# A change to a kernel

A Trainium2 kernel in raw Bass. Each change is traced through the code before it is run; then its result is given, and at the end why.

## The inputs

From the reference program:

~~~python
D_MODEL = 1024
BATCH = 1
SEQ = 256
DEPTH = 2
GRID_W = 64
CTX_LEN = 256
N_MIXERS = 2
N_SUB = 3
D_FF = 2816
MACARON_W = 0.5
NORM_EPS = 1e-6
GDN_DK = 128
GDN_DV = 128
GDN_HEADS = D_MODEL // GDN_DV
GDN_CONV = 5
GDN_CHUNK = 64
GDN_IN = 4 * D_MODEL + 4 * GDN_HEADS
DIFF_HD = 64
DIFF_VD = 2 * DIFF_HD
DIFF_HEADS = D_MODEL // DIFF_VD
DIFF_IN = 3 * D_MODEL
Q_BLOCK = 128
ROPE_BASE = 10000.0
N_GDN = (DEPTH + 1) // 2
N_DIFF = DEPTH // 2
kernel_name = 'hybrid_gdn_diffattn_macaron_dit'
F32 = jnp.float32
_drawn_inputs = setup_inputs
def setup_inputs(seed: int = 0) -> dict:
    key = jax.random.key(seed)
    ks = jax.random.split(key, 24)
    nrm = jax.random.normal
    D = D_MODEL
    dt = jnp.exp(jax.random.uniform(ks[12], (N_GDN, 2, GDN_HEADS), F32, math.log(1e-3), math.log(1e-1)))
    return {
        'x': nrm(ks[0], (BATCH, SEQ, D), F32),
        'c': nrm(ks[1], (BATCH, D), F32),
        'ctx': nrm(ks[2], (BATCH, CTX_LEN, D), F32),
        'c_ctx': nrm(ks[3], (D,), F32),
        'w_mod': nrm(ks[4], (DEPTH, D, N_SUB * 3 * D), F32) * (0.5 * D ** -0.5),
        'b_mod': nrm(ks[5], (DEPTH, N_SUB * 3 * D), F32) * 0.02,
        'norm_pre': 1.0 + 0.02 * nrm(ks[6], (DEPTH, N_SUB, D), F32),
        'norm_post': 1.0 + 0.02 * nrm(ks[7], (DEPTH, N_SUB, D), F32),
        'ffn_w_in': nrm(ks[8], (DEPTH, 2, D, 2 * D_FF), F32) * D ** -0.5,
        'ffn_w_out': nrm(ks[9], (DEPTH, 2, D_FF, D), F32) * D_FF ** -0.5,
        'gdn_w_in': nrm(ks[10], (N_GDN, D, GDN_IN), F32) * D ** -0.5,
        'gdn_conv': nrm(ks[11], (N_GDN, GDN_CONV, 3 * D), F32) * GDN_CONV ** -0.5,
        'gdn_A_log': jnp.log(jax.random.uniform(ks[13], (N_GDN, 2, GDN_HEADS), F32, 1.0, 16.0)),
        'gdn_dt_bias': dt + jnp.log(-jnp.expm1(-dt)),
        'gdn_o_gain': 1.0 + 0.02 * nrm(ks[14], (N_GDN, GDN_DV), F32),
        'gdn_w_out': nrm(ks[15], (N_GDN, D, D), F32) * D ** -0.5,
        'diff_w_in': nrm(ks[16], (N_DIFF, D, DIFF_IN), F32) * D ** -0.5,
        'diff_lambda': nrm(ks[17], (N_DIFF, 4, DIFF_HD), F32) * 0.1,
        'diff_subln': 1.0 + 0.02 * nrm(ks[18], (N_DIFF, DIFF_VD), F32),
        'diff_w_out': nrm(ks[19], (N_DIFF, D, D), F32) * D ** -0.5,
    }
def setup_inputs(seed=0):
    import zlib
    import numpy as np
    out = dict(_drawn_inputs(seed))
    spreads = {}
    factors = {'norm_pre': 4.066,
     'norm_post': 5.508,
     'gdn_o_gain': 8.0,
     'diff_lambda': 5.719,
     'diff_subln': 8.0}
    for name, (base, spread) in spreads.items():
        noise = np.random.default_rng([zlib.crc32(name.encode()), seed]).standard_normal(out[name].shape)
        drawn = base * np.exp(spread * noise) if base else spread * noise
        out[name] = __import__('jax').numpy.asarray(drawn.astype(out[name].dtype))
    for name, factor in factors.items():
        out[name] = (out[name] * factor).astype(out[name].dtype)
    return out
~~~

## The kernel

This version passes the check below. Parts that the changes do not touch are left out, as marked.

~~~python
import math
from contextlib import ExitStack, contextmanager
import numpy as np
import concourse.bass as bass
from concourse import mybir
F32 = mybir.dt.float32
ALU = mybir.AluOpType
ACT = mybir.ActivationFunctionType
AX_X = mybir.AxisListType.X
ds = bass.ds
P = 128
D = 1024
KC = D // P
LAT = 256
CTX = 256
TOK = CTX + LAT
DFF = 2816
FC = DFF // P
DEPTH = 2
NSUB = 3
HEADS = 8
TAPS = 5
PAD = TAPS // 2
GRID_W = 64
HALF = 64
NC = TOK // P
# ... lines 27 to 38 left out
SUBS = [("ffn", 0, 0), ("gdn", 0, 1), ("ffn", 0, 2), ("ffn", 1, 0), ("diff", 1, 1), ("ffn", 1, 2)]
# ... lines 40 to 52 left out
def constant_blocks():
# ... lines 54 to 71 left out
    half = HALF // 2
# ... lines 73 to 81 left out
    at, places = 0, {}
# ... lines 83 to 86 left out
class Steps:
    def __init__(self, eng, sem):
        self.eng, self.sem, self.n, self.i, self.stride = eng, sem, 0, None, 0
# ... lines 90 to 93 left out
    def link(self, ins):
        self.eng.wait_ge(self.sem, self.did(ins))
    @contextmanager
    def loop(self, count, stride):
        with self.eng.Fori(0, count) as i:
            before = self.n
            self.i, self.stride = i, stride
            yield i
            assert self.n - before == stride, (self.n - before, stride)
        self.i, self.n = None, before + count * stride
SEMAPHORES = """
# ... lines 105 to 111 left out
 out_squared ssq_added post_sum post_rooted post_recip post_root y_scaled
 x_squared x_summed pre_sum pre_rooted pre_recip pre_root h_scaled h_ready
# ... lines 114 to 120 stand in the diff
 v_turned v_scaled k_turned k_copied v_fixed
 ks_done r_done w_done vs_done vo_done s_done s_updated o_done o_scaled o_turned
# ... lines 123 to 127 left out
def hybrid_backbone(nc, x, c, ctx_in, c_ctx, w_mod, b_mod, norm_pre, norm_post, ffn_w_in, ffn_w_out,
# ... lines 129 to 139 left out
    with ExitStack() as ctx:
        def sb(name, shape):
            return ctx.enter_context(nc.sbuf_tensor(name, shape, F32))
        S = {name: ctx.enter_context(nc.semaphore(name)) for name in SEMAPHORES}
        w_landed = [ctx.enter_context(nc.semaphore(f"w_landed{i}")) for i in range(SLOTS)]
        m_landed = [ctx.enter_context(nc.semaphore(f"m_landed{i}")) for i in range(MSLOTS)]
        bank = ctx.enter_context(nc.psum_tensor("bank", [P, 8, 512], F32))
        cst = sb("cst", [P, n_const])
        xs = sb("xs", [P, KC, TOK])
        hs = sb("hs", [P, KC, TOK])
        big = sb("big", [P, 4 * KC, TOK])
# ... lines 151 to 160 left out
        pack = sb("pack", [P, 7, NC * 2 * HEADS])
        lam_row = sb("lam_row", [P, 4 * HALF])
        alog = sb("alog", [P, 2 * HEADS])
        dtb = sb("dtb", [P, 2 * HEADS])
        eps_col = sb("eps_col", [P, 4])
        ROOM = 7464
        room = sb("room", [P, ROOM])
        class Carver:
            def __init__(self, area, size):
                self.area, self.size, self.at = area, size, 0
            def __call__(self, *shape):
                ap = self.area[:, self.at:self.at + int(np.prod(shape))]
                self.at += int(np.prod(shape))
                assert self.at <= self.size, (self.at, self.size)
                if len(shape) == 2:
                    ap = ap.rearrange("p (a b) -> p a b", a=shape[0])
                return ap
        def k_(name):
            at, n = places[name]
            return cst[:, at:at + n]
        ident, ones = k_("ident"), k_("ones")
        flat_big = big[:, :, :].rearrange("p a b -> p (a b)")
        flat_hs = hs[:, :, :].rearrange("p a b -> p (a b)")
        carve = Carver(room, ROOM)
# ... lines 185 to 193 left out
        carve = Carver(cst[:, 2 * P:2 * P + 8 * LAT], 8 * LAT)
        p1c = [carve(LAT) for _ in range(AHEAD)]
        c11 = [carve(LAT) for _ in range(AHEAD)]
        carve = Carver(flat_big[:, FC * TOK:4 * KC * TOK], (4 * KC - FC) * TOK)
# ... lines 198 to 200 left out
        carve = Carver(room, ROOM)
        convp = carve(2, 2 * (LAT + 2 * PAD))
# ... lines 203 to 233 stand in the diff
        o_sq = ring[:, 0, LEFT:LEFT + TOK]
        carve = Carver(room, ROOM)
# ... lines 236 to 246 left out
        carve = Carver(flat_hs, KC * TOK)
# ... lines 248 to 257 left out
        F_G, F_SUM, F_BETA, F_TAIL, F_TOTAL, F_NEG, F_ROOT = range(7)
# ... lines 259 to 263 left out
        def k_root(h, t):
            return pack[:, F_ROOT, h * NC + t:h * NC + t + 1]
        def q_term(h, t):
            at = HEADS * NC + h * NC + t
            return pack[:, F_ROOT, at:at + 1]
        ch = [slice(t * P, (t + 1) * P) for t in range(NC)]
        n_lev = len(LEVELS)
# ... lines 271 to 277 stand in the diff
        rows_in = flat_big[:, 0:len(ROWS) * P].rearrange("p (a b) -> p a b", a=len(ROWS))
        x_in = flat_big[:, 1024:1024 + NC * D].rearrange("p (t d) -> p t d", t=NC)
        y_out = flat_big[:, 0:2 * D].rearrange("p (t d) -> p t d", t=2)
# ... lines 281 to 283 left out
        conv_col = prm[:, names.index("conv"), :]
        cond_col = prm[:, names.index("cond"), :]
        side = [slice(CTX, TOK), slice(0, CTX)]
        block = ctx.enter_context(nc.Block())
        def slot(s, k, width):
            return ring[:, s % SLOTS, 0:k * width].rearrange("p (k n) -> p k n", k=k)
# ... lines 290 to 300 left out
        def _(sp):
# ... lines 302 to 323 left out
            def load(w, unit, s, k, width, at, rows=P):
                sp.wait_ge(S["unit_started"], unit + 1)
                sp.dma_start(slot(s, k, width), w[:, ds(at, width)].rearrange("(k p) n -> p k n", p=rows)
                             ).then_inc(w_landed[s % SLOTS], 16)
            for n, (kind, l, j) in enumerate(SUBS):
                u = unit0[n]
                if kind == "ffn":
                    w_in, w_out = ffn_w_in[l, j // 2], ffn_w_out[l, j // 2]
# ... lines 332 to 337 left out
                    uo = u + FC
# ... lines 339 to 344 left out
                    if n < 4:
                        for r in range(4):
                            load(w_out, uo + KC + r, uo + KC + r, FC, P, r * P)
# ... lines 348 to 360 stand in the diff
            sp.dma_start(out[0].rearrange("(t p) d -> p t d", p=P), y_out).then_inc(S["out_landed"], 16)
            sp.wait_ge(S["out_landed"], 16)
        @block.gpsimd
        def _(pool):
# ... lines 365 to 371 left out
            def of(sem, n, per, k):
                pool.wait_ge(S[sem], n * per + k)
# ... lines 374 to 377 left out
                nc.gpsimd.tensor_tensor(qk_sq[u % 4], big[:, u, :], big[:, u, :], ALU.mult).then_inc(S["qk_squared"], 1)
            def delta_round(n, g, h, f):
# ... lines 380 to 403 left out
                for d in range(2):
                    of("expg_done", n, 2, d + 1)
                    nc.gpsimd.tensor_tensor(qdec[n % 3][:, d, :], big[:, n, :], qdec[n % 3][:, d, :], ALU.mult
# ... lines 407 to 412 stand in the diff
            def k_fix(n, par):
                nc.gpsimd.tensor_copy(kall[par][:, 0:CTX].unsqueeze(1), big[:, ds(n + KC, 1), 0:CTX]).then_inc(S["k_fixed"], 1)
            def v_fix_rows(n, par):
                nc.gpsimd.tensor_copy(vhead[par], v_rows[:, :, ds(n * P, P)]).then_inc(S["v_fixed"], 1)
            def head_leaves(n):
                of("attn_root", n, 1, 1)
                nc.gpsimd.tensor_tensor(big[:, ds(n + 3 * KC, 1), 0:LAT], oat.unsqueeze(1), rat.unsqueeze(1), ALU.mult
                                        ).then_inc(S["head_closed"], 1)
# ... lines 421 to 434 left out
        def _(pe):
            mm = nc.tensor.matmul
            turn = nc.tensor.transpose
# ... lines 438 to 461 left out
            def unit_wait(unit, s):
                s %= SLOTS
                pe.wait_ge(w_landed[s], (unit - s) * (16 // SLOTS) + 16)
# ... lines 465 to 511 left out
            for n, (kind, l, j) in enumerate(SUBS):
# ... lines 513 to 680 left out
                if n == 5:
# ... lines 682 to 703 left out
                    uo, go = u0 + FC, g0 + 2 * FC
                    def out_group(at, q, v, cols):
                        g = go + q
                        unit = uo + q
# ... lines 708 to 710 left out
                        for k in range(FC):
                            if q == 0 and k >= FC - 2:
                                pe.wait_ge(S["acc_freed"], go + 2 * (k - (FC - 2)) + 2)
                            last = mm(bank[:, g % 4, 0:LAT], w[:, k, :], big[:, k, cols], start=(k == 0), stop=(k == FC - 1))
                            if k == 0:
                                last.then_inc(S["unit_started"], 1)
                        last.then_inc(S["acc_done"], 1)
# ... lines 718 to 758 stand in the diff
                        if n == 1:
# ... lines 760 to 768 left out
                    def gram_pair(n):
                        of("subtracted", n, 2, 2)
                        for t in range(NC):
                            last = mm(bank[:, 6 + t // 2, (t % 2) * 256:(t % 2) * 256 + 256].rearrange("p (a b) -> p a b", a=2),
                                      big[:, n + KC, ch[t]], big[:, n:n + KC + 1:KC, ch[t]], start=True, stop=True)
                        last.then_inc(S["grams"], 1)
                    def spread_blocks(n):
                        of("rows_spread", n, 2, 2)
                        if n > 2:
                            of("head_closed", n - 3, 1, 2)
                        mm(bank[:, 5 - n % 2, :], k_("same"), rows_at, start=True, stop=True).then_inc(S["blocks_done"], 1)
# ... lines 780 to 825 left out
                    def state_keys(h, st):
                        for d in range(2):
                            of("s_updated", h, 6, 2 * (st - 1) + d + 1)
                            mm(bank[:, 2 + d, 0:P], big[:, h + KC, ch[WALK[d][st]]], state[:, d, :], start=True, stop=True
                               ).then_inc(S["ks_done"], 1)
                    def new_values(h, st):
                        for d in range(2):
                            t = WALK[d][st]
# ... lines 834 to 839 stand in the diff
                               r0[:, d, :] if st else big[:, h + 2 * KC, ch[t]], start=True, stop=True).then_inc(S["w_done"], 1)
# ... lines 841 to 864 left out
                    def delta_round(n, g, h, f):
                        if n is not None:
                            spread_decays(n)
                        if g is not None:
                            first_turns(g)
                        for q in range(n_lev):
                            if h is not None and q:
# ... lines 872 to 883 stand in the diff
                                turn_out(f)
# ... lines 885 to 888 left out
                            if h is not None:
# ... lines 890 to 896 stand in the diff
                    def out_group(at, q, v, cols):
                        r = q // 2
                        unit_wait(uo + r, uo + r)
                        group(go + at * KC + q, go + q, slot(uo + r, KC, 256)[:, :, (q % 2) * P:(q % 2 + 1) * P],
                              lambda k: big[:, 2 * KC + k, cols], cols=LAT,
# ... lines 902 to 926 left out
                    def of(sem, n, per, k):
                        pe.wait_ge(S[sem], n * per + k)
# ... lines 929 to 993 left out
        def _(act):
# ... lines 995 to 1033 left out
            for n, (kind, l, j) in enumerate(SUBS):
# ... lines 1035 to 1078 left out
                if n == 5:
                    width, jj0 = LAT, 0
                    def gates(i, r):
                        for jj in range(2):
                            act.wait_ge(S["acc_done"], g0 + i * 4 + jj + 1)
                            act.wait_ge(S["acc_freed"], g0 + i * 4 + 2 * jj + 2)
                            fn(sg[:, jj, 0:width], bank[:, (g0 + jj) % 4, 0:width], ACT.Silu).then_inc(S["silu_done"], 1)
                    nc.scalar.preload_act_table(ACT.Silu)
                    with act.Fori(0, FC // 2) as i:
                        gates(i, 0)
# ... lines 1089 to 1126 stand in the diff
                        of("first_turned", g, 2, 1)
                        fn(tt_[:, 0, :], bank[:, 0, :], ACT.Copy).then_inc(S["first_copied"], 1)
                        of("first_turned", g, 2, 2)
                        fn(yy[g % 2][:, 1, :], bank[:, 1, :], ACT.Copy).then_inc(S["first_copied"], 1)
                    def exp_sums(n):
                        for d in range(2):
                            of("spread_done", n, 2, d + 1)
                            fn(qdec[n % 3][:, d, :], bank[:, 6 + d, :], ACT.Exp).then_inc(S["expg_done"], 1)
                    def decays(n):
                        for d in range(2):
                            of("bounded", n, 2, d + 1)
                            fn(decay[n % 3][:, d, :], decay[n % 3][:, d, :], ACT.Exp).then_inc(S["decays_done"], 1)
# ... lines 1139 to 1171 left out
                    def delta_round(n, g, h, f):
# ... lines 1173 to 1177 left out
                            root_out(f)
# ... lines 1179 to 1184 stand in the diff
                                scale_v(g)
                            if g is not None and q < n_lev - 1:
                                copy_t(g, q)
                            if n is not None and q == 0:
# ... lines 1189 to 1194 stand in the diff
                if kind == "diff":
                    for q in range(KC):
                        g = g0 + q
                        act.wait_ge(S["acc_done"], g + 1)
                        fn(big[:, KC + q, :], bank[:, g % 4, :], ACT.Copy).then_inc(S["acc_freed"], 1)
# ... lines 1200 to 1211 left out
                    def of(sem, n, per, k):
                        act.wait_ge(S[sem], n * per + k)
# ... lines 1214 to 1286 left out
        def _(dve):
# ... lines 1288 to 1398 left out
            for n, (kind, l, j) in enumerate(SUBS):
                g0 = group0[n]
                if n in FAST:
# ... lines 1402 to 1425 left out
                    def pair(j, c, short=False, sums=True, mod=None, mod_layer=0):
# ... lines 1427 to 1432 left out
                        sums = sums and c % 2 == 1
# ... lines 1434 to 1469 left out
                if n == 5:
                    def products(i):
                        for jj in range(2):
                            dve.wait_ge(S["acc_done"], g0 + i * 4 + jj + 3)
                            dve.wait_ge(S["silu_done"], i * 2 + jj + 1)
                            v_.tensor_tensor(big[:, ds(i * 2 + jj, 1), 0:LAT], bank[:, (g0 + 2 + jj) % 4, 0:LAT].unsqueeze(1),
                                             sg[:, jj, 0:LAT].unsqueeze(1), ALU.mult).then_inc(S["acc_freed"], 2)
                    with dve.Fori(0, FC // 2) as i:
                        products(i)
                    go = g0 + 2 * FC
# ... lines 1480 to 1523 stand in the diff
                    v_.memset(lamv[:, 7:8], 0.0).then_inc(S["sums_copied"], 1)
# ... lines 1525 to 1536 stand in the diff
                    def over_chunks(name):
                        return k_(name).unsqueeze(1).to_broadcast([P, NC, P])
                    gram = bank[:, 6:8, :].rearrange("p b f -> p (b f)").rearrange("p (t a c) -> p t a c", t=NC, a=2)
                    def subtract_sums(n):
                        for d in range(2):
                            of("expg_done", n, 2, d + 1)
                            v_.tensor_tensor(chunks(decay[n % 3][:, d, :]), chunks(bank[:, 6 + d, :]),
                                             per_token(F_SUM, d, n), ALU.subtract).then_inc(S["subtracted"], 1)
                    def bound(n):
                        for d in range(2):
                            of("subtracted", n, 2, d + 1)
                            v_.tensor_scalar(decay[n % 3][:, d, :], decay[n % 3][:, d, :], 0.0, None, ALU.min
                                             ).then_inc(S["bounded"], 1)
                    def make_m2(n):
                        of("grams", n, 1, 1)
                        for d in range(2):
                            of("with_beta", n, 2, d + 1)
                            v_.tensor_tensor(chunks(m2t[n % 2][:, d, :]), gram[:, :, 1, :], chunks(m2t[n % 2][:, d, :]), ALU.mult
                                             ).then_inc(S["m2_done"], 1)
                    def make_intra(n):
                        for d in range(2):
                            of("incl_done", n, 2, d + 1)
                            v_.tensor_tensor(chunks(decay[n % 3][:, d, :]), gram[:, :, 0, :], chunks(decay[n % 3][:, d, :]), ALU.mult
                                             ).then_inc(S["intra_done"], 1)
                    place = k_("place").unsqueeze(1).to_broadcast([P, 2 * NC, BASE])
                    def pack_rows(n):
                        for d in range(2):
                            of("below_done", n, 2, d + 1)
                            v_.tensor_reduce(packed[:, d * NC:(d + 1) * NC, :],
                                             below[d].rearrange("p (t k i) -> p t i k", t=NC, k=P // BASE), axis=AX_X, op=ALU.add
                                             ).then_inc(S["row_packed"], 1)
                        of("row_packed", n, 2, 2)
                        v_.tensor_tensor(packed, place, packed, ALU.subtract).then_inc(S["rows_ready"], 1)
                    def solve(n):
                        steps.link(v_.tensor_copy(solved, place))
                        of("blocks_done", n, 1, 1)
                        rows = bank[:, 5 - n % 2, :].rearrange("p (m i j) -> p m i j", m=2 * NC, i=BASE)
                        for i in range(1, BASE):
                            steps.link(v_.tensor_tensor(terms[:, :, 0:i + 1], rows[:, :, i, 0:i + 1], solved[:, :, 0:i + 1], ALU.mult))
                            steps.link(v_.tensor_reduce(solved[:, :, i:i + 1], terms[:, :, 0:i + 1], axis=AX_X, op=ALU.add))
                    def place_base(n, h):
                        for d in range(2):
                            if d == 0 and h is not None:
                                of("w_done", h, 2 * NC, 2 * NC - 1)
                            dst = yy[n % 2][:, 0, :] if d == 0 else tt_[:, 1, :]
                            shape = [P, NC, P // BASE, BASE]
                            v_.tensor_tensor(in_blocks(dst), solved[:, d * NC:(d + 1) * NC, :].unsqueeze(2).to_broadcast(shape),
                                             k_("same").rearrange("p (k i) -> p k i", i=BASE).unsqueeze(1).to_broadcast(shape),
                                             ALU.mult).then_inc(S["base_done"], 1)
# ... lines 1586 to 1601 left out
                    def next_state(h, st):
                        for d in range(2):
# ... lines 1604 to 1606 left out
                            else:
                                of("s_updated", h, 6, 2 * (st - 1) + d + 1)
# ... lines 1609 to 1614 stand in the diff
                                         ).then_inc(S["head_closed"], 1)
                    def delta_round(n, g, h, f):
                        for q in range(n_lev):
# ... lines 1618 to 1628 left out
                            if n is not None and q == 2:
                                make_intra(n)
                                pack_rows(n)
                            if g is not None:
                                update_y(g, q)
                            if f is not None and q == 1:
# ... lines 1635 to 1643 stand in the diff
                    lp = lam_row[:, :].rearrange("p (a b c) -> p a b c", a=2, b=2)
                    steps.link(v_.tensor_tensor(lam_prod[:, :, :], lp[:, :, 0, :], lp[:, :, 1, :], ALU.mult))
                    v_.tensor_reduce(lamv[:, 0:2], lam_prod[:, :, :], axis=AX_X, op=ALU.add).then_inc(S["lam_exp"], 1)
# ... lines 1647 to 1651 left out
                    def of(sem, n, per, k):
                        dve.wait_ge(S[sem], n * per + k)
# ... lines 1654 to 1733 left out
def kernel(**inputs):
# ... lines 1735 to 1740 left out
    for name in _INS:
        a = _np.ascontiguousarray(inputs[name])
        arrays[f"in_{name}"] = a
        args.append(nc.dram_tensor(f"in_{name}", a.shape, _mybir.dt.from_np(a.dtype), kind="ExternalInput").ap())
    consts = _np.concatenate(list(constant_blocks().values()), axis=1)
    arrays["in_consts"] = consts
    args.append(nc.dram_tensor("in_consts", consts.shape, _mybir.dt.from_np(consts.dtype), kind="ExternalInput").ap())
    args.append(nc.dram_tensor("out_0", (1, LAT, D), _mybir.dt.float32, kind="ExternalOutput").ap())
# ... lines 1749 to 1751 left out
~~~

## The check

Each version is built for the chip and then run in the instruction-level simulator with its race detector on. The run must end, and the outputs must be finite and agree with the reference within bounds. A version can fail by a data race, a semaphore race, a deadlock, NaN or inf, wrong values, a read of memory that it has not written, or a refusal by the build. The simulator fills memory that was never written with NaN and refuses most reads of bytes that still belong to an earlier tile.

## Change 1, to the kernel above

~~~diff
--- before.py
+++ after.py
@@ -114,7 +114,7 @@
  act_steps dve_steps
  conv_done
  ab_turned b_sigmoid a_abs a_exp g_ready G_summed G_exp head_closed
- qkv_ready qk_squared qk_summed sums_copied k_root
+ qkv_ready qk_squared qk_summed sums_copied k_root g_fields gate_exp
  spread_done expg_done subtracted bounded decays_done with_beta m2_done incl_done intra_done qdec_done grams
  below_done row_packed rows_ready rows_spread blocks_done base_done
  first_turned first_copied p1_done p1_masked y_done y_updated t_turned t_copied
@@ -203,31 +203,34 @@
         conv_in = convp.rearrange("p a (s t) -> p a s t", s=2)
         convs = carve(2, TOK)
         ab = carve(TOK)
-        gate_t = carve(8, NC * 2 * HEADS)
         qk_sq = [carve(TOK) for _ in range(4)]
-        k_sum = carve(HEADS * NC)
-        k_inv = carve(HEADS * NC)
-        carve = Carver(flat_hs, KC * TOK)
-        yy = [carve(2, TOK), carve(2, TOK)]
-        tt_ = carve(2, TOK)
-        p1m = carve(2, TOK)
         carve = Carver(mring[:, :, :].rearrange("p a b -> p (a b)"), MSLOTS * D)
         m2t = [carve(2, TOK), carve(2, TOK)]
         decay = [carve(2, TOK), carve(2, TOK)]
-        carve = Carver(room, ROOM)
-        decay.append(carve(2, TOK))
-        qdec = [carve(2, TOK), carve(2, TOK), carve(2, TOK)]
-        ktok = [carve(TOK), carve(TOK)]
+        carve = Carver(flat_hs, KC * TOK)
+        yy_late, decay_late, qdec_late = carve(2, TOK), carve(2, TOK), carve(2, TOK)
+        ktok_late = carve(TOK)
         state = carve(2, P)
         r0 = carve(2, P)
+        carve = Carver(room, ROOM)
+        yy = [carve(2, TOK), yy_late]
+        tt_ = carve(2, TOK)
+        p1m = carve(2, TOK)
+        qdec = [carve(2, TOK), carve(2, TOK), qdec_late]
+        decay.append(decay_late)
+        ktok = [carve(TOK), ktok_late]
+        gate_e = [room[:, carve.at:carve.at + TOK], room[:, carve.at + TOK:carve.at + 2 * TOK]]
         vs = carve(2, P)
         vo = carve(2, P)
+        gate_t = room[:, carve.at:carve.at + 8 * NC * 2 * HEADS].rearrange("p (a b) -> p a b", a=8)
         o_tok = carve(TOK)
         packed = carve(2 * NC, BASE)
         solved = carve(2 * NC, BASE)
         terms = carve(2 * NC, BASE)
         ssq_o = carve(NC)
         root_o = carve(NC)
+        k_sum = carve(HEADS * NC)
+        k_inv = carve(HEADS * NC)
         LEFT = KC * 256
         below = [ring[:, 3, LEFT:LEFT + TOK], ring[:, 1, LEFT:LEFT + TOK]]
         rows_at = ring[:, 2, LEFT:LEFT + TOK]
@@ -271,7 +274,7 @@
         def rounds(one_round):
             def head(i):
                 return i if 0 <= i < HEADS else None
-            for i in range(HEADS + 3):
+            for i in range(1, HEADS + 3):
                 one_round(head(i), head(i - 1), head(i - 2), head(i - 3))
         def in_blocks(a):
             return a.rearrange("p (t k i) -> p t k i", t=NC, k=P // BASE)
@@ -348,13 +351,14 @@
                 else:
                     w_in, w_out = (gdn_w_in[0], gdn_w_out[0]) if kind == "gdn" else (diff_w_in[0], diff_w_out[0])
                     parts = [0, D, 2 * D, 3 * D] if kind == "gdn" else [D, 0, 2 * D]
+                    uo = u
                     for i, at in enumerate(parts):
                         for r in range(4):
-                            load(w_in, u + i * 4 + r, u + r, KC, 256, at + r * 256)
-                    uo = u + 4 * len(parts)
-                    if kind == "gdn":
-                        load(w_in, uo, uo, KC, 4 * HEADS, 4 * D)
-                        uo += 1
+                            load(w_in, uo, uo, KC, 256, at + r * 256)
+                            uo += 1
+                        if kind == "gdn" and i == 0:
+                            load(w_in, uo, uo, KC, 4 * HEADS, 4 * D)
+                            uo += 1
                     for r in range(4):
                         load(w_out, uo + r, uo + r, KC, 256, r * 256)
             sp.wait_ge(S["y_copied"], KC)
@@ -407,6 +411,7 @@
                                             ).then_inc(S["qdec_done"], 1)
             pool.wait_ge(S["consts_landed"], 32)
             pool.wait_ge(S["head_closed"], 1)
+            delta_round(0, None, None, None)
             rounds(delta_round)
             pool.wait_ge(S["head_closed"], HEADS + 1)
             mod_loads(1)
@@ -718,41 +723,55 @@
                 if kind != "ffn":
                     first_four()
                 if kind == "gdn":
-                    def in_unit(i, r):
-                        unit_wait(u0 + i * 4 + r, u0 + r)
-                        for jj in range(2):
-                            q = 2 * r + jj
-                            group(g0 + i * 8 + q, g0 + q, slot(u0 + r, KC, 256)[:, :, jj * P:(jj + 1) * P],
-                                  lambda k: hs[:, k, :], starts=(jj == 0))
+                    def in_group(unit, jj, g):
+                        if jj == 0:
+                            unit_wait(unit, unit)
+                        group(g, g, slot(unit, KC, 256)[:, :, jj * P:(jj + 1) * P], lambda k: hs[:, k, :], starts=(jj == 0))
                     def square_sums(u):
                         pe.wait_ge(S["qk_squared"], u + 1)
                         for t in range(NC):
-                            last = mm(bank[:, 7, u * NC + t:u * NC + t + 1], qk_sq[u % 4][:, t * P:(t + 1) * P], ones[:, 0:1],
+                            last = mm(bank[:, 4, u * NC + t:u * NC + t + 1], qk_sq[u % 4][:, t * P:(t + 1) * P], ones[:, 0:1],
                                       start=True, stop=True)
                         last.then_inc(S["qk_summed"], 1)
-                    for r in (2, 3):
-                        in_unit(0, r)
-                    with pe.Fori(1, 3) as it:
-                        for r in range(4):
-                            in_unit(it, r)
-                    for r in range(4):
-                        in_unit(3, r)
-                        for u in range(4 * r, 4 * r + 4):
-                            square_sums(u)
-                    ua, ga = u0 + 16, g0 + 32
+                    for q in range(4, KC):
+                        in_group(u0 + q // 2, q % 2, g0 + q)
+                    ua, ga = u0 + 4, g0 + KC
                     unit_wait(ua, ua)
                     group(ga, ga, slot(ua, KC, 4 * HEADS), lambda k: hs[:, k, :], rows=4 * HEADS, starts=True)
-                    pe.wait_ge(S["acc_freed"], ga + 1 + 4)
-                    for t in range(NC):
-                        last = turn(bank[:, 4, t * 32:(t + 1) * 32], ab[0:32, t * P:(t + 1) * P], ident[0:32, 0:32])
-                    last.then_inc(S["ab_turned"], 1)
                     pe.wait_ge(S["consts_landed"], 32)
-                    pe.wait_ge(S["g_ready"], 1)
-                    for d in range(2):
-                        mm(bank[:, 5, d * 32:(d + 1) * 32].rearrange("p (n h) -> p n h", n=NC), k_(f"incl{d}"),
-                           gate_t[:, 2, :].rearrange("p (n h) -> p n h", n=NC)[:, :, d * HEADS:(d + 1) * HEADS],
-                           start=True, stop=True)
-                    mm(bank[:, 6, 0:64], ones, gate_t[:, 2, :], start=True, stop=True).then_inc(S["G_summed"], 1)
+                    for i in range(2):
+                        for q in range(KC):
+                            in_group(ua + 1 + 4 * i + q // 2, q % 2, ga + 1 + KC * i + q)
+                            square_sums(KC * i + q)
+                            if i == 0 and q == 1:
+                                pe.wait_ge(S["acc_freed"], ga + 1 + 4)
+                                for t in range(NC):
+                                    last = turn(bank[:, 7, t * 32:(t + 1) * 32], ab[0:32, t * P:(t + 1) * P], ident[0:32, 0:32])
+                                last.then_inc(S["ab_turned"], 1)
+                            if i == 0 and q == 5:
+                                pe.wait_ge(S["g_ready"], 1)
+                                for d in range(2):
+                                    mm(bank[:, 5, d * 32:(d + 1) * 32].rearrange("p (n h) -> p n h", n=NC), k_(f"incl{d}"),
+                                       gate_t[:, 2, :].rearrange("p (n h) -> p n h", n=NC)[:, :, d * HEADS:(d + 1) * HEADS],
+                                       start=True, stop=True)
+                                mm(bank[:, 6, 0:64], ones, gate_t[:, 2, :], start=True, stop=True).then_inc(S["G_summed"], 1)
+                    uz, gz = u0 + 13, g0 + 25
+                    def late_gate(i, half):
+                        unit, g = uz + i // 2, gz + i
+                        if half == 0:
+                            if i % 2 == 0:
+                                unit_wait(unit, unit)
+                            pe.wait_ge(S["acc_freed"], g + (2 if i < 6 else 3))
+                        w = slot(unit, KC, 256)[:, :, (i % 2) * P:(i % 2 + 1) * P]
+                        for k in range(4 * half, 4 * half + 4):
+                            last = mm(bank[:, 2 + i % 2, :], w[:, k, :], hs[:, k, :], start=(k == 0), stop=(k == KC - 1),
+                                      skip_group_check=True)
+                            if k == 0 and i % 2 == 0:
+                                last.then_inc(S["unit_started"], 1)
+                        if half:
+                            last.then_inc(S["acc_done"], 1)
+                    def of(sem, n, per, k):
+                        pe.wait_ge(S[sem], n * per + k)
                     def of(sem, n, per, k):
                         pe.wait_ge(S[sem], n * per + k)
                     def spread_decays(n):
@@ -834,6 +853,8 @@
                             if st:
                                 of("r_done", h, 6, 2 * (st - 1) + d + 1)
                             elif d == 0:
+                                if h == 0:
+                                    pe.wait_ge(S["acc_freed"], gz + KC - 1 + 5)
                                 of("v_scaled", h, 1, 1)
                                 of("y_updated", h, 2 * n_lev, 2 * n_lev)
                             mm(bank[:, 2 + d, P:2 * P], yy[h % 2][:, d, ch[t]],
@@ -872,12 +893,16 @@
                                 state_keys(h, q)
                             if g is not None:
                                 level_p1(g, q)
+                            if g == 0:
+                                late_gate(4 + q, 0)
                             if n is not None and q == 3:
                                 spread_blocks(n)
                             if h is not None:
                                 new_values(h, q)
                             if g is not None:
                                 level_y(g, q)
+                            if g == 0:
+                                late_gate(4 + q, 1)
                             if n is not None and q == 0:
                                 gram_pair(n)
                             if f is not None and q == 1:
@@ -890,7 +915,16 @@
                                 outputs(h, q)
                             if g is not None and q < n_lev - 1:
                                 level_turn(g, q)
+                    pe.wait_ge(S["g_fields"], 1)
+                    spread_decays(0)
+                    in_group(uz, 0, gz)
+                    gram_pair(0)
+                    in_group(uz, 1, gz + 1)
+                    in_group(uz + 1, 0, gz + 2)
+                    spread_blocks(0)
+                    in_group(uz + 1, 1, gz + 3)
                     pe.wait_ge(S["head_closed"], 1)
+                    pe.wait_ge(S["acc_freed"], gz + 3 + 5)
                     rounds(delta_round)
                     pe.wait_ge(S["head_closed"], HEADS + 1)
                     uo, go = u0 + 17, g0 + 33
@@ -1089,38 +1123,47 @@
                     go = g0 + 2 * FC
                 if kind == "gdn":
                     def conv_chunk(i, q):
-                        g = g0 + i * 8 + q
+                        g = g0 + i * KC + q + (1 if i else 0)
                         act.wait_ge(S["acc_done"], g + 1)
-                        fn(conv_in[:, q % 2, :, PAD:PAD + LAT], bank[:, (g0 + q) % 4, :].rearrange("p (s t) -> p s t", s=2),
+                        fn(conv_in[:, q % 2, :, PAD:PAD + LAT], bank[:, g % 4, :].rearrange("p (s t) -> p s t", s=2),
                            ACT.Copy).then_inc(S["acc_freed"], 1)
-                        act.wait_ge(S["conv_done"], i * 8 + q + 1)
-                        fn(big[:, ds(i * 8 + q, 1), :], convs[:, q % 2, :], ACT.Silu).then_inc(S["qkv_ready"], 1)
+                        act.wait_ge(S["conv_done"], i * KC + q + 1)
+                        fn(big[:, i * KC + q, :], convs[:, q % 2, :], ACT.Silu).then_inc(S["qkv_ready"], 1)
                     act.wait_ge(S["pads_zeroed"], 1)
-                    with act.Fori(0, 3) as i:
-                        for q in range(KC):
-                            conv_chunk(i, q)
                     for q in range(KC):
-                        g = g0 + 24 + q
-                        act.wait_ge(S["acc_done"], g + 1)
-                        fn(big[:, 3 * KC + q, :], bank[:, g % 4, :], ACT.Silu).then_inc(S["acc_freed"], 1)
-                    g = g0 + 32
+                        conv_chunk(0, q)
+                    g = g0 + KC
                     act.wait_ge(S["acc_done"], g + 1)
                     fn(ab[0:32, :], bank[0:32, g % 4, :], ACT.Copy).then_inc(S["acc_freed"], 1)
-                    act.wait_ge(S["ab_turned"], 1)
-                    act.wait_ge(S["a_abs"], 1)
-                    fn(gate_t[:, 3, :].rearrange("p (n h) -> p n h", n=NC),
-                       bank[:, 4, 0:P].rearrange("p (n h) -> p n h", n=NC)[:, :, 16:32], ACT.Sigmoid).then_inc(S["b_sigmoid"], 1)
-                    steps.link(fn(gate_t[:, 1, :], gate_t[:, 1, :], ACT.Exp, scale=-1.0))
-                    fn(gate_t[:, 1, :], gate_t[:, 1, :], ACT.Ln, bias=eps_col[:, 2:3])
-                    fn(alog[:, :], alog[:, :], ACT.Exp).then_inc(S["a_exp"], 1)
-                    act.wait_ge(S["G_exp"], 1)
-                    fn(gate_t[:, 4, :], bank[:, 6, 0:64], ACT.Exp)
-                    fn(gate_t[:, 7, :], gate_t[:, 6, :], ACT.Exp)
-                    fn(gate_t[:, 5, :], gate_t[:, 5, :], ACT.Exp).then_inc(S["G_exp"], 1)
+                    for q in range(KC):
+                        conv_chunk(1, q)
+                        if q == 2:
+                            act.wait_ge(S["ab_turned"], 1)
+                            act.wait_ge(S["a_abs"], 1)
+                            fn(gate_t[:, 3, :].rearrange("p (n h) -> p n h", n=NC),
+                               bank[:, 7, 0:P].rearrange("p (n h) -> p n h", n=NC)[:, :, 16:32], ACT.Sigmoid
+                               ).then_inc(S["b_sigmoid"], 1)
+                            nc.scalar.preload_act_table_set("natural_log_exp_and_others")
+                            steps.link(fn(gate_t[:, 1, :], gate_t[:, 1, :], ACT.Exp, scale=-1.0))
+                            fn(gate_t[:, 1, :], gate_t[:, 1, :], ACT.Ln, bias=eps_col[:, 2:3])
+                            fn(alog[:, :], alog[:, :], ACT.Exp).then_inc(S["a_exp"], 1)
+                        if q == 6:
+                            act.wait_ge(S["G_exp"], 1)
+                            fn(gate_t[:, 4, :], bank[:, 6, 0:64], ACT.Exp)
+                            fn(gate_t[:, 7, :], gate_t[:, 6, :], ACT.Exp)
+                            fn(gate_t[:, 5, :], gate_t[:, 5, :], ACT.Exp).then_inc(S["G_exp"], 1)
+                    for q in range(KC):
+                        conv_chunk(2, q)
                     nc.scalar.preload_act_table_set("natural_log_exp_and_others")
-                    act.wait_ge(S["sums_copied"], 1)
-                    steps.link(fn(k_sum, k_sum, ACT.Ln))
-                    fn(pack[:, F_ROOT, 0:HEADS * NC], k_sum, ACT.Exp, scale=0.5).then_inc(S["k_root"], 1)
+                    gz = g0 + 25
+                    def gate_exp(i):
+                        g = gz + i
+                        act.wait_ge(S["acc_done"], g + 1)
+                        if i > 1:
+                            act.wait_ge(S["acc_freed"], g + 3)
+                        steps.link(fn(gate_e[i % 2], bank[:, (2 + i % 2) if i > 3 else g % 4, :], ACT.Exp, scale=-1.0))
+                        steps.link(fn(gate_e[i % 2], gate_e[i % 2], ACT.Ln, bias=eps_col[:, 2:3]))
+                        fn(gate_e[i % 2], gate_e[i % 2], ACT.Exp, scale=-1.0).then_inc(S["gate_exp"], 1)
                     def of(sem, n, per, k):
                         act.wait_ge(S[sem], n * per + k)
                     def first_copies(g):
@@ -1179,6 +1222,8 @@
                         for q in range(n_lev):
                             if h is not None:
                                 scale_new(h, q)
+                            if g == 0:
+                                gate_exp(4 + q)
                             if g is not None and q == 2:
                                 copy_k(g)
                             if g is not None and q == 3:
@@ -1189,6 +1234,13 @@
                                 decays(n)
                             if f is not None and q == 0:
                                 scale_out(f)
+                    exp_sums(0)
+                    act.wait_ge(S["sums_copied"], 1)
+                    steps.link(fn(k_sum, k_sum, ACT.Ln))
+                    fn(pack[:, F_ROOT, 0:HEADS * NC], k_sum, ACT.Exp, scale=0.5).then_inc(S["k_root"], 1)
+                    decays(0)
+                    for i in range(4):
+                        gate_exp(i)
                     act.wait_ge(S["head_closed"], 1)
                     rounds(delta_round)
                     go = g0 + 33
@@ -1480,44 +1532,50 @@
                 if kind == "gdn":
                     dve.wait_ge(S["consts_landed"], 32)
                     v_.memset(convp, 0.0).then_inc(S["pads_zeroed"], 1)
-                    with steps.loop(3, KC * (TAPS - 1)) as i:
-                        for q in range(KC):
-                            dve.wait_ge(S["acc_freed"], g0 + 4 + i * KC + q + 1)
-                            o = convs[:, q % 2, :].rearrange("p (s t) -> p s t", s=2)
-                            def tap(t, i=i, q=q):
-                                return conv_col[:, ds(i * KC + (t * 3 * KC + q), 1)]
-                            steps.link(v_.tensor_scalar(o, conv_in[:, q % 2, :, 0:LAT], tap(0), None, ALU.mult))
-                            for t in range(1, TAPS):
-                                last = v_.scalar_tensor_tensor(o, conv_in[:, q % 2, :, t:t + LAT], tap(t), o, ALU.mult, ALU.add)
-                                if t < TAPS - 1:
-                                    steps.link(last)
-                            last.then_inc(S["conv_done"], 1)
-                    for q in range(KC):
-                        dve.wait_ge(S["acc_freed"], g0 + 24 + q + 1 + 4)
-                        v_.tensor_scalar(big[:, 3 * KC + q, :], big[:, 3 * KC + q, :], cond_col[:, 16:17], None, ALU.mult)
+                    def conv_chunk(i, q):
+                        dve.wait_ge(S["acc_freed"], g0 + 4 + i * KC + q + (2 if i else 1))
+                        o = convs[:, q % 2, :].rearrange("p (s t) -> p s t", s=2)
+                        def tap(t):
+                            at = i * KC + t * 3 * KC + q
+                            return conv_col[:, at:at + 1]
+                        steps.link(v_.tensor_scalar(o, conv_in[:, q % 2, :, 0:LAT], tap(0), None, ALU.mult))
+                        for t in range(1, TAPS):
+                            last = v_.scalar_tensor_tensor(o, conv_in[:, q % 2, :, t:t + LAT], tap(t), o, ALU.mult, ALU.add)
+                            if t < TAPS - 1:
+                                steps.link(last)
+                        last.then_inc(S["conv_done"], 1)
                     def by_token(a):
                         return gate_t[:, a, :].rearrange("p (n h) -> p n h", n=NC)
                     def over_tokens(a):
                         return a.unsqueeze(1).to_broadcast([P, NC, 2 * HEADS])
-                    dve.wait_ge(S["ab_turned"], 1)
-                    dve.wait_ge(S["lam_landed"], 48)
-                    steps.link(v_.tensor_tensor(by_token(0), bank[:, 4, 0:P].rearrange("p (n h) -> p n h", n=NC)[:, :, 0:16],
-                                                over_tokens(dtb[:, :]), ALU.add))
-                    v_.scalar_tensor_tensor(gate_t[:, 1, :], gate_t[:, 0, :], -1.0, gate_t[:, 0, :], ALU.mult, ALU.max
-                                            ).then_inc(S["a_abs"], 1)
-                    steps.link(v_.tensor_scalar(gate_t[:, 6, :], gate_t[:, 0, :], 0.0, None, ALU.max))
-                    dve.wait_ge(S["a_exp"], 1)
-                    steps.link(v_.tensor_tensor(gate_t[:, 0, :], gate_t[:, 6, :], gate_t[:, 1, :], ALU.add))
-                    v_.scalar_tensor_tensor(by_token(2), by_token(0), -1.0, over_tokens(alog[:, :]), ALU.mult, ALU.mult
-                                            ).then_inc(S["g_ready"], 1)
-                    dve.wait_ge(S["G_summed"], 1)
-                    steps.link(v_.tensor_copy(gate_t[:, 6, :].rearrange("p (n d h) -> p d n h", n=NC, d=2),
-                                              bank[:, 5, 0:64].rearrange("p (d n h) -> p d n h", d=2, n=NC)))
-                    v_.tensor_tensor(gate_t[:, 5, :], bank[:, 6, 0:64], gate_t[:, 6, :], ALU.subtract).then_inc(S["G_exp"], 1)
-                    dve.wait_ge(S["b_sigmoid"], 1)
-                    dve.wait_ge(S["G_exp"], 2)
+                    for q in range(KC):
+                        conv_chunk(0, q)
+                    for q in range(KC):
+                        conv_chunk(1, q)
+                        if q == 1:
+                            dve.wait_ge(S["ab_turned"], 1)
+                            dve.wait_ge(S["lam_landed"], 48)
+                            steps.link(v_.tensor_tensor(by_token(0), bank[:, 7, 0:P].rearrange("p (n h) -> p n h", n=NC)[:, :, 0:16],
+                                                        over_tokens(dtb[:, :]), ALU.add))
+                            v_.scalar_tensor_tensor(gate_t[:, 1, :], gate_t[:, 0, :], -1.0, gate_t[:, 0, :], ALU.mult, ALU.max
+                                                    ).then_inc(S["a_abs"], 1)
+                            steps.link(v_.tensor_scalar(gate_t[:, 6, :], gate_t[:, 0, :], 0.0, None, ALU.max))
+                        if q == 3:
+                            dve.wait_ge(S["a_exp"], 1)
+                            steps.link(v_.tensor_tensor(gate_t[:, 0, :], gate_t[:, 6, :], gate_t[:, 1, :], ALU.add))
+                            v_.scalar_tensor_tensor(by_token(2), by_token(0), -1.0, over_tokens(alog[:, :]), ALU.mult, ALU.mult
+                                                    ).then_inc(S["g_ready"], 1)
+                        if q == 6:
+                            dve.wait_ge(S["G_summed"], 1)
+                            steps.link(v_.tensor_copy(gate_t[:, 6, :].rearrange("p (n d h) -> p d n h", n=NC, d=2),
+                                                      bank[:, 5, 0:64].rearrange("p (d n h) -> p d n h", d=2, n=NC)))
+                            v_.tensor_tensor(gate_t[:, 5, :], bank[:, 6, 0:64], gate_t[:, 6, :], ALU.subtract).then_inc(S["G_exp"], 1)
+                            v_.tensor_copy(pack[:, F_SUM, :], gate_t[:, 6, :])
+                            v_.tensor_copy(pack[:, F_G, :], gate_t[:, 2, :]).then_inc(S["g_fields"], 1)
+                    for q in range(KC):
+                        conv_chunk(2, q)
                     dve.wait_ge(S["qk_summed"], 2 * HEADS)
-                    sums = bank[:, 7, 0:2 * HEADS * NC]
+                    sums = bank[:, 4, 0:2 * HEADS * NC]
                     v_.tensor_scalar(pack[:, F_ROOT, HEADS * NC:], sums[:, 0:HEADS * NC], EPS, EPS * P, ALU.add, ALU.mult)
                     steps.link(v_.tensor_scalar(k_sum, sums[:, HEADS * NC:], EPS, None, ALU.add))
                     steps.link(v_.reciprocal(k_inv, k_sum))
@@ -1525,12 +1583,11 @@
                     by_head = k_inv.rearrange("p (h t) -> p t h", h=HEADS).unsqueeze(2).to_broadcast([P, NC, 2, HEADS])
                     def by_direction(a):
                         return a.rearrange("p (n d h) -> p n d h", n=NC, d=2)
-                    v_.tensor_copy(pack[:, F_G, :], gate_t[:, 2, :])
-                    v_.tensor_copy(pack[:, F_SUM, :], gate_t[:, 6, :])
+                    dve.wait_ge(S["b_sigmoid"], 1)
+                    dve.wait_ge(S["G_exp"], 2)
                     v_.tensor_copy(pack[:, F_TOTAL, :], gate_t[:, 4, :])
                     steps.link(v_.tensor_tensor(by_direction(pack[:, F_BETA, :]), by_direction(gate_t[:, 3, :]), by_head, ALU.mult))
                     v_.tensor_tensor(pack[:, F_TAIL, :], pack[:, F_BETA, :], gate_t[:, 5, :], ALU.mult)
-                    dve.wait_ge(S["k_root"], 1)
                     v_.tensor_scalar(pack[:, F_NEG, :], gate_t[:, 7, :], -1.0, None, ALU.mult).then_inc(S["head_closed"], 1)
                     def of(sem, n, per, k):
                         dve.wait_ge(S[sem], n * per + k)
@@ -1609,6 +1666,11 @@
                                 last = v_.scalar_tensor_tensor(state[:, d, :], state[:, d, :], col(F_TOTAL, d, WALK[d][st], h),
                                                                bank[:, 2 + d, 2 * P:3 * P], ALU.mult, ALU.add)
                             last.then_inc(S["s_updated"], 1)
+                    gz = g0 + 25
+                    def gate_scale(i):
+                        of("gate_exp", i, 1, 1)
+                        v_.scalar_tensor_tensor(big[:, 3 * KC + i, :], bank[:, (2 + i % 2) if i > 3 else (gz + i) % 4, :],
+                                                cond_col[:, 16:17], gate_e[i % 2], ALU.mult, ALU.mult).then_inc(S["acc_freed"], 1)
                     def close(f):
                         of("o_turned", f, 1, 1)
                         v_.tensor_tensor(big[:, f + 2 * KC, :], bank[:, 4 + f % 2, :], big[:, f + 3 * KC, :], ALU.mult
@@ -1635,9 +1697,25 @@
                                 close(f)
                             if h is not None and q < NC - 1:
                                 next_state(h, q)
+                            if g == 0 and q < 3:
+                                gate_scale(4 + q)
+                        if n == 1:
+                            dve.wait_ge(S["acc_done"], gz + KC)
                         if n is not None:
                             place_base(n, h)
-                    dve.wait_ge(S["head_closed"], 1)
+                        if g == 0:
+                            gate_scale(7)
+                    subtract_sums(0)
+                    bound(0)
+                    gate_scale(0)
+                    make_m2(0)
+                    gate_scale(1)
+                    make_intra(0)
+                    pack_rows(0)
+                    gate_scale(2)
+                    solve(0)
+                    place_base(0, None)
+                    gate_scale(3)
                     rounds(delta_round)
                     go = g0 + 33
                 if kind == "diff":
~~~

### Trace

**Step 1, hunks in order.**
1. Semaphore names `g_fields` and `gate_exp` are added.
2. Buffers move. `yy[0]`, `tt_`, `p1m`, `qdec[0..1]`, `ktok[0]` go to `room`; `yy[1]`, `decay[2]`, `qdec[2]`, `ktok[1]`, `state`, `r0` go to `flat_hs`. `gate_e` and `gate_t` are unadvanced views of `room`.
3. `rounds` starts at 1.
4. Sync: unit order becomes 4 units, the a/b unit, then 12 units.
5. Pool: explicit `delta_round(0, ...)`.
6. PE: square sums move to bank 4, a/b turns to bank 7; new `late_gate` in banks 2 and 3; round 0 is unrolled around four gate groups.
7. `new_values` gains an `acc_freed` wait; `delta_round` gains `late_gate` halves.
8. ACT: loops are unrolled, gate math is interleaved, `gate_exp` is new; the k root moves.
9. DVE: the same interleaving; `gate_scale` is new; the wait on `k_root` goes.

**Step 2, space.** In `room`, the conv phase has convp 0–1040, convs 1040–2064, ab 2064–2576, qk_sq 2576–4624. The head phase has yy[0] 0–1024, tt_ 1024–2048, p1m 2048–3072, qdec 3072–5120, ktok[0] 5120–5632, vs and vo 5632–6144, o_tok 6144–6656. BASE is 8, since `rows` splits 512 columns into 8 squares; packed, solved, terms end at 6848, the roots at 6856, k_sum and k_inv at 6920. The limit is 7464. `flat_hs` takes 3·1024+512+256+256 = 4096 = KC·TOK exactly, and the assert is `<=`. `gate_e[0]` is 5632–6144 (over vs, vo) and `gate_e[1]` is 6144–6656, exactly `gate_t`.

**Step 3, units and groups.** The loads number a/b as u0+4, then u0+5..8, u0+9..12, u0+13..16, output u0+17. PE uses `ua = u0 + 4`, `ua + 1 + 4 * i + q // 2` giving 5..12, `uz = u0 + 13`, `uo = u0 + 17`. They match. Groups: 0..7, a/b 8, then 9..24, gz = g0+25..32, go = g0+33. Unit starts: one per jj == 0, and `late_gate` increments at i = 4 and 6. The total remains 21 with the output.

**Step 4, conv handshakes.** Group g freed means `acc_freed` = g+5. DVE waits `g0 + 4 + i*KC + q + (2 if i else 1)`: for i=0, q=0, g0+5; for i=1, q=0, g=g0+9, g0+14; for i=2, q=7, g=g0+24, g0+29. All equal g+5. ACT reads `bank[:, g % 4, :]`, the bank PE now uses.

**Step 5, can the gate interleave deadlock?** PE at i=0, q=1 turns a/b after ACT's copy. DVE sends `a_abs` after conv (1,1); ACT after conv (1,2) sends `a_exp`; DVE after conv (1,3) sends `g_ready`. PE waits for it at q=5, when groups up to q=5 were already issued, so conv (1,3) has its data. `G_summed` follows, and DVE and ACT at q=6 take `G_exp` 1 then 2. `square_sums(8+q)` needs conv (1,q), already issued by then. No cycle.

**Step 6, bank reuse.** `spread_decays(0)` overwrites banks 6 and 7. DVE's reads precede `g_fields` in its queue. Does ACT's Exp of bank 6 precede it? PE has passed `square_sums(15)`, which needs `qk_squared` 16 and so conv (1,7), issued by ACT after its q=6 block. Both engines are strict FIFO by the Trainium skill's PSUM page. ACT's sigmoid on bank 7 waits `a_abs`, so the two readers do not collide.

**Step 7, early writes into the conv area.** `exp_sums(0)` writes qdec[0], 3072–4096, over qk_sq; it waits `spread_done`, after PE's last square sum. `place_base(0, None)` writes yy[0] and `tt_[:, 1, :]` (1536–2048, convs); DVE earlier waited `expg_done`, which ACT issues after its last Silu of convs. Both ordered.

**Step 8, `gate_e[1]` over `gate_t`.** `gate_exp(1)` follows `decays(0)`, which waits `bounded`, queued on DVE after the `F_NEG` read of `gate_t[:, 7, :]`, the last gate_t read. Closed. Reuse of a half waits `acc_freed, g + 3` = gz+(i-2)+5, the `gate_scale` two back.

**Step 9, hs still being read.** `late_gate` reads `hs` in round 1 (n=1, g=0). The first write there is `place_base(1, None)` into yy[1]; `dve.wait_ge(S["acc_done"], gz + KC)` sits before it. `decay[2]`, `qdec[2]`, `ktok[1]`, `state`, `r0` belong to round 2, behind that wait on DVE or behind PE's later products. Round 1's `first_copies(0)` writes `yy[0]`, in `room`.

**Step 10, banks 2 and 3.** PE waits `acc_freed` gz+8 before `rounds`, so all four gate groups are read. `late_gate(6)` waits g+3 = gz+9, `gate_scale(4)`'s increment; i=7 waits gz+10. h is None in round 1; for h=0 `new_values` waits gz+12, all eight gates. That also protects vs over `gate_e[0]`. The banks of the k and v turns are left out.

**Step 11, round-1 cycles.** PE q=0: p1, half 0, y, half 1, `gram_pair(1)`. `gram_pair` needs `subtracted(1)`, hence `exp_sums(1)`. Would ACT reach it only after `gate_exp(4)`? The printed q == 0 branch for n contains `decays(n)`; the call of `exp_sums` stands in left-out lines. `gate_exp(4)` needs only half 1, which precedes `gram_pair`, so even that order completes unless DVE subtracts before masking p1, which is unseen. ACT's `copy_t(g, 0)` comes before the `decays` branch and needs PE past `gram_pair(1)`, so an `exp_sums` there would have hung the passing kernel; it lies earlier, apart from the gate. q=2 needs `gate_scale(4)` from DVE's q=0; q=3 needs `gate_scale(5)`. DVE's final `acc_done` wait follows its own p1 and y work, and `gate_scale(7)` follows. No cycle.

**Step 12, the dropped `k_root` wait.** Who orders readers of `F_ROOT`? ACT writes it before `gate_exp`, whose `steps.link` waits for later ACT work, and DVE waits `gate_exp`. Users by head come in rounds from 1 on. Neither queue can overtake it.

**Step 13, values.** z·exp(−ln(1+exp(−z))) is silu; `eps_col[:, 2:3]` serves the same log1p in the softplus, so it is 1. Gate inputs are tens at most, far from Exp overflow. `gate_scale` has one PSUM tensor, one SBUF tensor and a column scalar: legal. Splitting an accumulation over two halves keeps `start` at k=0 alone in its bank.

**Step 14, weighing.** No printed line yields a fault. The riskiest access is `place_base(1)` into `flat_hs` while gate products read `hs`, closed by `dve.wait_ge(S["acc_done"], gz + KC)`. Residual risk lies in the left-out bank choices and waits. The forecast is a pass.

Verdict before the run: it passes the check (chance of passing: 82 in 100).

### Result

The version passed the check. It also gave the right result on a Trainium2 chip.

## Why change 1 passed

A near version failed with a data race:

~~~text
PsumBankConflict: PSUM bank conflict (core 0): PE WRITE(bank) and the earlier DVE READ(bank) both use PSUM bank 3, partitions 0-31, and nothing orders them: the earlier instruction is DVE instruction #487 and engine PE is only synchronized with DVE instructions through #486.
[cut]
~~~

From that version to this one:

~~~diff
--- before.py
+++ after.py
@@ -854,4 +854,6 @@
                                 of("r_done", h, 6, 2 * (st - 1) + d + 1)
                             elif d == 0:
+                                if h == 0:
+                                    pe.wait_ge(S["acc_freed"], gz + KC - 1 + 5)
                                 of("v_scaled", h, 1, 1)
                                 of("y_updated", h, 2 * n_lev, 2 * n_lev)
~~~

The tightest place is the handover of banks 2 and 3 from the last gates to head 0. In round 1, `late_gate(7, 1)` leaves gate 7 in `bank[:, 2 + i % 2, :]`, bank 3. DVE reads it in `gate_scale(7)`, which comes after `place_base(n, h)` at the end of its round. In round 2, `new_values(0, 0)` writes columns P to 2P of bank 2, then bank 3.

The waits on `v_scaled` and `y_updated` do not cover that read: the last `update_y(0, 3)` precedes it on DVE. `pe.wait_ge(S["acc_freed"], gz + KC - 1 + 5)` does. A freed group g brings the count to g + 5, so gz + 12 needs `gate_scale(7)`'s increment.

The near version lacks only those two lines. Its message names a PE write against DVE read #487 in bank 3, with PE synchronized through #486. Likely #486 is the second instruction of `place_base(1, None)` and #487 is `gate_scale(7)`; the message names neither call.

The rule comes from the message and from the Trainium skill's PSUM page: accesses by two engines to one bank and quadrant must be ordered, even at different columns. The near version on a chip: not run. The PSUM page says an overlap there raises an error and can corrupt the read.

The trace in hindsight. Step 10 decided it: it names the gz+12 wait as covering all eight gates, which is the line the near version lacks. The final ranking instead put `place_base(1)` into `flat_hs` first; that access is real and closed by its own wait.

The room offsets, group numbers and the gz+9, gz+10 and gz+12 counts recount correctly.

Step 10 left the banks of the k and v turns open, step 11 inferred where `exp_sums` is called, and step 13 guessed the size of the gate inputs. The pass settles for the simulator that no conflict, hang or overflow came from these, and the chip run gave right values.

To carry over. When work is moved into PSUM banks that a later phase reuses, find the last reader in its engine's queue and check that the next writer's wait covers that very instruction, since waits on earlier instructions of the same engine do not cover it.
